# A change to a kernel

A Trainium2 kernel in Tile for eight cores. Each change is traced through the code before it is run; then its result is given, and at the end why.

## The inputs

From the reference program:

~~~python
D_MODEL = 2048
BATCH = 1
SEQ = 512
DEPTH = 2
N_MIXERS = 2
NORM_EPS = 1e-6
ATT_HEADS = 16
ATT_HEAD_DIM = 128
ATT_WIDTH = ATT_HEADS * ATT_HEAD_DIM
IDX_HEADS = 16
IDX_HEAD_DIM = 64
TOPK_MAX = 256
Q_BLOCK = 128
A_IN = 4 * ATT_WIDTH + IDX_HEADS * IDX_HEAD_DIM + IDX_HEAD_DIM + IDX_HEADS
REL_BUCKETS = 32
REL_MAX_DIST = 128
SSM_EXPAND = 2
SSM_INNER = SSM_EXPAND * D_MODEL
SSM_HEAD_DIM = 64
SSM_HEADS = SSM_INNER // SSM_HEAD_DIM
SSM_GROUPS = 8
SSM_STATE = 128
SSM_CONV = 4
SSM_CHUNK = 128
SSM_CONV_CH = SSM_INNER + 2 * SSM_GROUPS * SSM_STATE
B_IN = SSM_INNER + SSM_CONV_CH + SSM_HEADS
N_A_LAYERS = (DEPTH + N_MIXERS - 1) // N_MIXERS
N_B_LAYERS = DEPTH // N_MIXERS
kernel_name = "hybrid_dsa_ssd_interleaved"
_drawn_inputs = setup_float32
def setup_float32(seed: int = 0) -> dict:
    key = jax.random.key(0)
    ks = jax.random.split(key, 16)
    f32 = jnp.float32
    x = jax.random.normal(ks[0], (BATCH, SEQ, D_MODEL), f32)
    norm_w = 1.0 + 0.02 * jax.random.normal(ks[1], (DEPTH, D_MODEL), f32)
    a_w_in = jax.random.normal(ks[2], (N_A_LAYERS, D_MODEL, A_IN), f32) * D_MODEL ** -0.5
    a_w_out = jax.random.normal(ks[3], (N_A_LAYERS, ATT_WIDTH, D_MODEL), f32) * ATT_WIDTH ** -0.5
    rel_bias = 0.5 * jax.random.normal(ks[4], (REL_BUCKETS, ATT_HEADS), f32)
    b_w_in = jax.random.normal(ks[5], (N_B_LAYERS, D_MODEL, B_IN), f32) * D_MODEL ** -0.5
    b_conv_w = jax.random.normal(ks[6], (N_B_LAYERS, SSM_CONV, SSM_CONV_CH), f32) * SSM_CONV ** -0.5
    b_conv_b = 0.01 * jax.random.normal(ks[7], (N_B_LAYERS, SSM_CONV_CH), f32)
    dt0 = jnp.exp(jax.random.uniform(ks[8], (N_B_LAYERS, SSM_HEADS), f32,
                                     math.log(1e-3), math.log(1e-1)))
    b_dt_bias = dt0 + jnp.log(-jnp.expm1(-dt0))
    b_a_log = jnp.log(jax.random.uniform(ks[9], (N_B_LAYERS, SSM_HEADS), f32, 1.0, 16.0))
    b_d = 1.0 + 0.1 * jax.random.normal(ks[10], (N_B_LAYERS, SSM_HEADS), f32)
    b_norm_w = 1.0 + 0.02 * jax.random.normal(ks[11], (N_B_LAYERS, SSM_INNER), f32)
    b_w_out = jax.random.normal(ks[12], (N_B_LAYERS, SSM_INNER, D_MODEL), f32) * SSM_INNER ** -0.5
    final_norm_w = 1.0 + 0.02 * jax.random.normal(ks[13], (D_MODEL,), f32)
    return {"x": x, "norm_w": norm_w, "a_w_in": a_w_in, "a_w_out": a_w_out, "rel_bias": rel_bias,
            "b_w_in": b_w_in, "b_conv_w": b_conv_w, "b_conv_b": b_conv_b, "b_dt_bias": b_dt_bias,
            "b_a_log": b_a_log, "b_d": b_d, "b_norm_w": b_norm_w, "b_w_out": b_w_out,
            "final_norm_w": final_norm_w}
def setup_float32(seed=0):
    import zlib
    import numpy as np
    out = dict(_drawn_inputs(seed))
    spreads = {}
    factors = {'b_conv_b': 5.589, 'b_norm_w': 4.043, 'final_norm_w': 2.774}
    for name, (base, spread) in spreads.items():
        noise = np.random.default_rng([zlib.crc32(name.encode()), seed]).standard_normal(out[name].shape)
        drawn = base * np.exp(spread * noise) if base else spread * noise
        out[name] = __import__('jax').numpy.asarray(drawn.astype(out[name].dtype))
    for name, factor in factors.items():
        out[name] = (out[name] * factor).astype(out[name].dtype)
    return out
def setup_inputs():
    return {k: jnp.asarray(v).astype(jnp.bfloat16) for k, v in setup_float32(0).items()}
~~~

## The kernel

This version passes the check below. Parts that the changes do not touch are left out, as marked.

~~~python
import math
import numpy as np
import ml_dtypes
from concourse import mybir
import concourse.bass as bass
BF = mybir.dt.bfloat16
F32 = mybir.dt.float32
AF = mybir.ActivationFunctionType
ALU = mybir.AluOpType
AX = mybir.AxisListType
NEG = -1e30
EPS = 1e-6
D = 2048
def input_shard_spec():
    a = ("core_a", "core_b", "hbm")
    return {
        "a_w_out": (None, None, a),
        "b_w_out": (None, None, a),
# ... lines 19 to 21 left out
        "b_a_log": (None, a),
        "b_dt_bias": (None, a),
        "final_norm_w": (a,),
    }
class _InOrder:
    def __init__(self, tc, engine):
        self._tc, self._engine = tc, engine
    def __getattr__(self, name):
        fn = getattr(self._engine, name)
        def call(*args, **kw):
            return self._tc.keep_in_program_order(fn(*args, **kw))
        return call
def _tables():
    bf = ml_dtypes.bfloat16
    eye = np.eye(128, dtype=np.float32)
    triu = np.triu(np.ones((128, 128), np.float32))
    q = np.arange(128)[:, None] % 64
    delta = (q == np.arange(64)[None, :]).astype(np.float32)
# ... lines 40 to 45 left out
    cb = np.concatenate([eye, triu, delta], axis=1).astype(bf)
# ... lines 47 to 49 left out
    causal = np.where(half * 256 + u <= 128 * i + p + 112, 0.0, NEG).astype(np.float32)
    return cb, onehot.astype(bf), eye, causal
def kernel(tc, ins, outs):
    nc = tc.nc
# ... lines 54 to 59 stand in the diff
    eye_d = nc.inline_tensor(eye_np, name="tab_eye")
    cau_d = nc.inline_tensor(causal_np, name="tab_causal")
    skew_d = nc.dram_tensor("skew_scratch", [2, 128 * 640], BF)
    x_d = ins["x"][0]
    awi = ins["a_w_in"][0]
    bwi = ins["b_w_in"][0]
    def after(ins_from, trig):
        tc.add_manual_dep(
            ins_from.ins, trig.ins.name,
            mybir.DependencyInfo(mybir.DependencyClass.Sync, mybir.DependencyReason.DATA),
            reason="load behind an exchange")
    from contextlib import ExitStack
    st = ExitStack()
    with st:
        P = st.enter_context(tc.sbuf_pool(name="keep", bufs=1))
        PS = st.enter_context(tc.psum_pool(name="psum", bufs=1))
        def acc(name):
            return PS.tile([128, 512], F32, name=name, tag="acc", bufs=4)
        def sm(name):
            return PS.tile([128, 512], F32, name=name, tag="sm", bufs=2)
        def tp(name):
            return PS.tile([128, 1024], BF, name=name, tag="tp", bufs=2)
        def keep(shape, dt, name, bufs=1, tag=None):
            return P.tile(shape, dt, name=name, tag=tag or name, bufs=bufs)
        pa_cm = tc.sbuf_pool(name="phase_a", bufs=1)
        A = pa_cm.__enter__()
        px_cm = tc.sbuf_pool(name="phase_x", bufs=1)
        X = px_cm.__enter__()
        def at(shape, dt, name, tag=None, bufs=1):
            return A.tile(shape, dt, name=name, tag=tag or name, bufs=bufs)
        def xt_(shape, dt, name, tag=None, bufs=1):
            return X.tile(shape, dt, name=name, tag=tag or name, bufs=bufs)
        iq_all = at([128, 8, 64], BF, "iq_all")
        ik_all = at([128, 8, 64], BF, "ik_all")
        mask_all = at([128, 4, 2, 256], BF, "mask_all")
        oA = [keep([128, 8, 258], BF, f"oA{i}") for i in range(4)]
        hA = [keep([128, 8, 258], BF, f"hA{i}") for i in range(4)]
# ... lines 97 to 112 stand in the diff
        nc.sync.dma_start(out=w_iq[:], in_=awi[:, bass.ds(pid * 128 + 8192, 128)].rearrange("(k p) c -> p k c", p=128))
        w_ik = at([128, 16, 2, 64], BF, "w_ik")
        nc.sync.dma_start(out=w_ik[:, :, 0, :], in_=awi[:, 9216:9280].rearrange("(k p) c -> p k c", p=128))
        w_iw = at([128, 16, 16], BF, "w_iw")
        nc.sync.dma_start(out=w_iw[:], in_=awi[:, 9280:9296].rearrange("(k p) c -> p k c", p=128))
        idf = keep([128, 128], F32, "idf")
# ... lines 119 to 121 left out
        def wA(name, sec):
            t = at([128, 16, 256], BF, name, tag="wA", bufs=3)
            d = nc.sync.dma_start(out=t[:], in_=awi[:, bass.ds(pid * 256 + sec * 2048, 256)].rearrange("(k p) c -> p k c", p=128))
# ... lines 125 to 145 stand in the diff
            nc.vector.tensor_tensor(out=dst[:, f + 1:f + 2], in0=src, in1=dst[:, f:f + 1], op=ALU.subtract)
        def row_of(ps_slice, col, name, eng=None):
            dg = P.tile([128, 128], F32, name=name, tag="diag", bufs=2)
            nc.vector.tensor_scalar(dg[:], idf[:], col, None, op0=ALU.mult)
            PE.matmul(ps_slice, lhsT=onesf[:], rhs=dg[:], start=True, stop=True)
        wps = acc("warm_ps")
        for _ in range(10):
            PE.matmul(wps[:].rearrange("p (a b) -> p a b", a=4), lhsT=oneb[:], rhs=oneb[:].unsqueeze(1).to_broadcast([128, 4, 128]), start=True, stop=True)
        Th = at([128, 2, 512], BF, "Th")
        skews = []
        for h in range(2):
            vr = xt_([128, 640], BF, f"vr{h}")
            p1, p2 = acc("vr1"), sm("vr2")
            lw = relb[:, h:h + 1].to_broadcast([33, 128])
# ... lines 160 to 165 left out
        PE.transpose(nwp[:, 0:16], nw_r[:], idb[0:16, 0:16])
# ... lines 167 to 169 left out
        ss0 = at([128, 4], F32, "ss0")
        for j in range(4):
            for hf in range(2):
                t = PS.tile([128, 1024], BF, name="xtp", tag="acc", bufs=4)
                for k8 in range(8):
                    k = hf * 8 + k8
                    PE.transpose(t[:, k8 * 128:(k8 + 1) * 128], x_n[j][:, k * 128:(k + 1) * 128], idb)
                js = slice(j * 128, (j + 1) * 128)
                nc.vector.tensor_tensor(
                    out=xT[:, hf * 8:hf * 8 + 5, js], in0=t[:, 0:640].rearrange("p (k t) -> p k t", k=5),
                    in1=nw0[:, hf * 8:hf * 8 + 5].unsqueeze(2).to_broadcast([128, 5, 128]), op=ALU.mult)
# ... lines 181 to 189 stand in the diff
        ps = acc("iq_ps")
        for k in range(16):
            PE.matmul(ps[:], lhsT=w_iq[:, k, :], rhs=xT[:, k, :], start=k == 0, stop=k == 15)
        xown = at([128, 16, 2, 4, 16], BF, "xown")
        for e in range(2):
            nc.vector.tensor_copy(xown[:, :, e], xT[:].rearrange("p k (i s t) -> p k i (s t)", i=4, s=8)[:, :, :, bass.ds(pid_v * 16, 16)])
        iqs = at([128, 8, 4, 16], BF, "iqs")
        nc.vector.tensor_copy(iqs[:].rearrange("q s i p -> q i s p"), ps[:].rearrange("q (i s p) -> q i s p", i=4, s=8))
        ps = sm("ik_ps")
        for k in range(16):
# ... lines 200 to 211 stand in the diff
        iw = at([128, 8], F32, "iw")
        iwv = ps[:, 0:16].rearrange("q (r e) -> q r e", e=2)
        nc.vector.tensor_copy(iw[0:64, :], iwv[0:64, :, 0])
        nc.vector.tensor_copy(iw[64:128, :], iwv[64:128, :, 1])
        wd = at([128, 8, 64], BF, "wd")
# ... lines 217 to 226 stand in the diff
            nc.sync.dma_start(out=skew_d[h].rearrange("(p r) -> p r", r=640), in_=skews[h][:])
        w_q, d = wA("w_q", 0)
        after(d, trig_iq)
# ... lines 230 to 232 left out
        with nc.allow_non_contiguous_dma(reason="small vectors"):
            nc.sync.dma_start(out=vb[:, 0:8], in_=ins["b_dt_bias"][0:1, :].to_broadcast([128, 8]))
            nc.sync.dma_start(out=vb[:, 8:16], in_=ins["b_a_log"][0:1, :].to_broadcast([128, 8]))
            nc.sync.dma_start(out=vb[:, 16:272], in_=ins["final_norm_w"][:].unsqueeze(0).to_broadcast([128, 256]))
            for e in range(2):
                nc.sync.dma_start(out=vb[e * 64:(e + 1) * 64, 272:276],
                                  in_=ins["b_d"][0:1, :].rearrange("o (q e) -> o q e", e=2)[:, :, e].to_broadcast([64, 4]))
        xo = keep([128, 4, 256], BF, "xo")
        nc.sync.dma_start(out=xo[:], in_=x_d[:, bass.ds(pid * 256, 256)].rearrange("(j p) c -> p j c", p=128))
        def wB(name, off, n, trig=None):
            t = keep([128, 16, n], BF, name)
            half = 8 if n >= 256 else 16
            for k0 in range(0, 16, half):
                d = nc.sync.dma_start(out=t[:, k0:k0 + half, :], in_=bwi[k0 * 128:(k0 + half) * 128, bass.ds(off, n)].rearrange("(k p) c -> p k c", p=128))
                if trig is not None:
                    after(d, trig)
            return t
# ... lines 250 to 255 left out
        py_cm = tc.sbuf_pool(name="phase_y", bufs=1, reuse_waits="tile")
        Y = py_cm.__enter__()
        def yt(shape, dt, name, tag=None, bufs=1):
            return Y.tile(shape, dt, name=name, tag=tag or name, bufs=bufs)
        rs0 = rsqrt_cols(ss0[:], 4, D, "rs0")
        def proj(w, c, name):
            ps = acc(name)
            for k in range(16):
                PE.matmul(ps[:], lhsT=w[:, k, c * 128:(c + 1) * 128], rhs=xT[:, k, :], start=k == 0, stop=k == 15)
            return ps
        qT = at([128, 2, 512], BF, "qT")
        kT = at([128, 2, 512], BF, "kT")
        sg = keep([128, 2, 512], BF, "sg")
        v_n = keep([128, 4, 256], BF, "v_n")
# ... lines 270 to 276 stand in the diff
            row_of(rrp[:, j * 128:(j + 1) * 128], rs0[:, j:j + 1], f"dg0_{j}")
        rrow = yt([128, 512], F32, "rrow")
        nc.scalar.activation(rrow[:], rrp[:], AF.Copy)
        rrow2 = yt([128, 256], F32, "rrow2")
        nc.vector.tensor_copy(rrow2[0:64, :], rrp[0:64, 0:256])
        nc.vector.tensor_copy(rrow2[64:128, :], rrp[64:128, 256:512])
        scaled(kT[:, 0, :], ps_k0, 1.0)
        for e in range(2):
            nc.vector.tensor_copy(iqd[e * 64:(e + 1) * 64, :, e, :], iq_all[e * 64:(e + 1) * 64, :, :])
        ikT = at([128, 512], BF, "ikT")
        nc.vector.tensor_copy(ikT[:].rearrange("p (i r t) -> p r i t", i=4, r=8), ik_all[:].rearrange("p r (i t) -> p r i t", i=4))
        rel = [yt([128, 512], BF, f"rel{r}", tag="rel", bufs=4) for r in range(8)]
        sc_ps = sm("sc_ps")
# ... lines 290 to 303 left out
        score = yt([128, 256], F32, "score")
        nc.vector.tensor_tensor(out=score[:], in0=sc_ps[:, 0:256], in1=rrow2[:], op=ALU.mult)
        nc.vector.tensor_tensor(out=score[:], in0=score[:], in1=cau[:, bass.ds(112 - pid_v * 16, 256)], op=ALU.add)
        tcol = tp("tcol")
        for c in range(6):
            PE.transpose(tcol[:, c * 8:(c + 1) * 8], rw[:, c * 128:(c + 1) * 128], idb[0:8, 0:8])
        cols = keep([128, 6, 8], F32, "cols")
        nc.scalar.activation(cols[:], tcol[:, 0:48].rearrange("p (c r) -> p c r", c=6), AF.Copy)
        vf = keep([128, 16 + 256 + 4], F32, "vf")
        nc.scalar.activation(vf[:], vb[:], AF.Copy)
        dtb, fnw, dcol = vf[:, 0:8], vf[:, 16:272], vf[:, 272:276]
        arow = keep([128, 8], F32, "arow")
        nc.scalar.activation(arow[:], vf[:, 8:16], AF.Exp)
# ... lines 317 to 332 stand in the diff
            nc.vector.tensor_tensor(out=cand[:, e * 16:e * 16 + 16], in0=Lav[:, e, :],
                                    in1=Lbv[:, 6 - e, 0:16] if e < 7 else Lbv[:, 7, 1:17], op=ALU.min)
        nc.vector.tensor_copy(cand[:, 128:129], Lb[:, 7:8])
        thr = yt([128, 1], F32, "thr")
        nc.vector.tensor_reduce(out=thr[0:64, :], in_=cand[:, 0:129], axis=AX.X, op=ALU.max)
# ... lines 338 to 365 stand in the diff
            for k in range(16):
                PE.matmul(ps[:, 0:256], lhsT=xT[:, k, j * 128:(j + 1) * 128], rhs=w_v[:, k, :], start=k == 0, stop=k == 15)
            nc.scalar.activation(v_n[:, j, :], ps[:, 0:256], AF.Copy, scale=rs0[:, j:j + 1])
        def gproj(j):
            ps = acc("g_ps")
            js = slice(j * 128, (j + 1) * 128)
# ... lines 372 to 374 left out
            gh = yt([128, 2, 128], F32, "gh", bufs=2)
            th = yt([128, 2, 128], F32, "gth", bufs=2)
            nc.vector.scalar_tensor_tensor(gh[:], ps[:, 0:256].rearrange("p (c t) -> p c t", c=2), 0.5,
                                           rrow[:, js].unsqueeze(1).to_broadcast([128, 2, 128]), op0=ALU.mult, op1=ALU.mult)
            nc.scalar.activation(th[:], gh[:], AF.Tanh)
            nc.vector.scalar_tensor_tensor(sg[:, :, js], th[:], 1.0, gh[:], op0=ALU.add, op1=ALU.mult)
        pns = {}
        def logits(i):
            W = (i + 1) * 128
            ts = slice(i * 128, (i + 1) * 128)
            for h in range(2):
                lg = acc("lg")
                PE.matmul(lg[:, 0:W], lhsT=qT[:, h, ts], rhs=kT[:, h, 0:W], start=True, stop=False)
                PE.matmul(lg[:, 0:W], lhsT=idb, rhs=Th[:, h, 512 - W:512], start=False, stop=i == 0)
                if i:
                    PE.matmul(lg[:, 0:W], lhsT=idb, rhs=mask_all[:, i].rearrange("p h f -> p (h f)")[:, 0:W], start=False, stop=True)
                mx = keep([128, 1], F32, f"mx{i}{h}", tag="mx", bufs=4)
                nc.vector.tensor_reduce(out=mx[:], in_=lg[:, 0:W], axis=AX.X, op=ALU.max, negate=True)
                pr = keep([128, 512], BF, f"pr{i}{h}", tag="pr", bufs=2)
                sm_ = keep([128, 1], F32, f"sme{i}{h}", tag="sme", bufs=4)
                nc.scalar.activation(pr[:, 0:W], lg[:, 0:W], AF.Exp, bias=mx[:], accum_out=sm_[:])
                rc = keep([128, 1], F32, f"rc{i}{h}", tag="rc", bufs=4)
                nc.vector.reciprocal(rc[:], sm_[:])
# ... lines 398 to 423 stand in the diff
                o_ = ps[:, j * 128:(j + 1) * 128]
                PE.matmul(o_, lhsT=xo[:, i, j * 128:(j + 1) * 128], rhs=idb, start=True, stop=False)
                for hh in range(16):
                    PE.matmul(o_, lhsT=wo[:, hh, j * 128:(j + 1) * 128],
                                     rhs=oA[i][:, hh // 2, (hh % 2) * 128:(hh % 2 + 1) * 128], start=False, stop=hh == 15)
            hp = P.tile([128, 258], BF, name=f"hp{i}", tag="hp", bufs=2)
            for j in range(2):
                nc.vector.tensor_scalar(hp[:, j * 128:(j + 1) * 128], ps[:, j * 128:(j + 1) * 128], cols[:, j, 6:7], None, op0=ALU.mult)
            sq = P.tile([128, 256], BF, name=f"wsq{i}", tag="wsq", bufs=2)
# ... lines 433 to 457 stand in the diff
        vproj(3)
        gproj(3)
# ... lines 460 to 462 left out
        Bp = st.enter_context(tc.sbuf_pool(name="phase_b", bufs=1, reuse_waits="tile"))
        def bt(shape, dt, name, bufs=2, tag=None):
# ... lines 465 to 471 stand in the diff
        sd = bt([128, 8, 64], F32, "sd", 1)
        T = [dict() for _ in range(4)]
        def gathered_rs(buf, f, width, name):
# ... lines 475 to 483 stand in the diff
            return ps
        def projx(i):
            t = T[i]
# ... lines 487 to 495 stand in the diff
            rp = sm("rb_ps")
            row_of(rp[:, 0:128], rs[:, 0:1], f"dg1_{i}")
            rb = t["rb"] = bt([128, 128], F32, "rb")
            nc.scalar.activation(rb[:], rp[:, 0:128], AF.Copy)
            d0 = bt([128, 8], F32, "d0")
            nc.vector.scalar_tensor_tensor(d0[:], pd[:, 0:8], rs[:, 0:1], dtb, op0=ALU.mult, op1=ALU.add)
            dt = t["dt"] = bt([128, 8], F32, "dt")
            nc.scalar.activation(dt[:], d0[:], AF.Softplus)
            dA = bt([128, 8], F32, "dA")
            nc.vector.tensor_tensor(out=dA[:], in0=dt[:], in1=arow[:], op=ALU.mult)
            hi = t["hi"] = bt([128, 8], BF, "hi")
            nc.vector.tensor_copy(hi[:], dA[:])
            lo = t["lo"] = bt([128, 8], BF, "lo")
            nc.vector.tensor_tensor(out=lo[:], in0=dA[:], in1=hi[:], op=ALU.subtract)
# ... lines 510 to 521 stand in the diff
            thz = bt([128, 4, 128], F32, "thz", tag="thc")
            nc.scalar.activation(thz[:], zz[:], AF.Tanh)
            sz = t["sz"] = bt([128, 4, 128], BF, "sz")
            nc.vector.scalar_tensor_tensor(sz[:], thz[:], 1.0, zz[:], op0=ALU.add, op1=ALU.mult)
        def conv(i):
            t = T[i]
            xc, hi, lo = t["xc"], t["hi"], t["lo"]
            pc = sm("acs_ps")
            PE.matmul(pc[:, 0:8], lhsT=triu, rhs=hi[:], start=True, stop=False)
            PE.matmul(pc[:, 0:8], lhsT=triu, rhs=lo[:], start=False, stop=True)
            nacs = bt([128, 8], F32, "nacs")
            nc.vector.tensor_scalar(nacs[:], pc[:, 0:8], -1.0, None, op0=ALU.mult)
            xs = t["xs"] = bt([128, 6, 128], BF, "xs")
            for cs in ((4, 5), (0, 1, 2, 3)):
                ps = acc("cv_ps")
# ... lines 537 to 543 stand in the diff
                pv_ = ps[:, 0:n * 128].rearrange("p (c t) -> p c t", c=n)
                nc.scalar.activation(thc[:, 0:n, :], pv_, AF.Tanh)
                nc.vector.scalar_tensor_tensor(xs[:, cs[0]:cs[-1] + 1, :], thc[:, 0:n, :], 1.0, pv_, op0=ALU.add, op1=ALU.mult)
            E = t["E"] = bt([128, 8, 128], BF, "E", 1)
            Eo = t["Eo"] = bt([128, 8, 128], BF, "Eo", 1)
            cd = t["cd"] = bt([128, 8], F32, "cd")
            for q in range(2):
                R = acc("R_ps")
                for hh in range(4):
                    h = q * 4 + hh
                    o_ = R[:, hh * 128:(hh + 1) * 128]
                    PE.matmul(o_, lhsT=hi[:, h:h + 1].to_broadcast([128, 128]), rhs=triu, start=True, stop=False)
                    PE.matmul(o_, lhsT=lo[:, h:h + 1].to_broadcast([128, 128]), rhs=triu, start=False, stop=True)
                Rv = R[:].rearrange("p (h t) -> p h t", h=4)
# ... lines 558 to 565 left out
        def turn(i):
            t = T[i]
            xs = t["xs"]
            xtp = t["xtp"] = tp("xs_t")
            for c in range(5):
                PE.transpose(xtp[:, c * 128:(c + 1) * 128], xs[:, c, :], idb)
            xt = t["xt"] = bt([128, 8, 64], BF, "xt")
            nc.vector.tensor_tensor(out=xt[:], in0=xtp[:, 0:512].rearrange("p (h c) -> p h c", h=8),
                                    in1=t["dt"][:].unsqueeze(2).to_broadcast([128, 8, 64]), op=ALU.mult)
            pcb = sm("cb_ps")
            PE.matmul(pcb[:, 0:128], lhsT=xs[:, 4, :], rhs=xs[:, 5, :], start=True, stop=True)
            cbm = t["cbm"] = bt([128, 128], BF, "cbm")
            nc.scalar.activation(cbm[:], pcb[:, 0:128], AF.Copy)
        def ssd(i):
            t = T[i]
            xs, E, Eo, xtp, xt, cbm = t["xs"], t["E"], t["Eo"], t["xtp"], t["xt"], t["cbm"]
            Gm = bt([128, 8, 128], BF, "Gm", 1)
            nc.vector.tensor_tensor(out=Gm[:], in0=E[:], in1=cbm[:].unsqueeze(1).to_broadcast([128, 8, 128]), op=ALU.mult)
            if i:
                Ch = bt([128, 8, 128], BF, "Ch", 1)
                nc.vector.tensor_tensor(out=Ch[:], in0=Eo[:], in1=xs[:, 5, :].unsqueeze(1).to_broadcast([128, 8, 128]), op=ALU.mult)
                stb = T[i - 1]["stb"]
            y = acc("y_ps")
            for c in range(4):
                PE.matmul(y[:, c * 128:(c + 1) * 128], lhsT=dsk[:, c, :], rhs=xs[:, c, :], start=c == 0, stop=False)
            for h in range(8):
                o_ = y[(h % 2) * 64:(h % 2 + 1) * 64, (h // 2) * 128:(h // 2 + 1) * 128]
                PE.matmul(o_, lhsT=xt[:, h, :], rhs=Gm[:, h, :], start=False, stop=i == 0 and h > 5)
                if i:
# ... lines 595 to 628 stand in the diff
            ps = T[i]["ob"]
            for kt in range(k0, k1):
                PE.matmul(ps[:, 0:256], lhsT=uA[i][:, kt // 4, (kt % 4) * 128:(kt % 4 + 1) * 128], rhs=wob[:, kt, :], start=kt == 0, stop=kt == 31)
        def out_b(i):
            rs = gathered_rs(uA[i], 512, 4096, f"rs2_{i}")
            ps = T[i]["ob"]
            x2 = bt([128, 256], F32, "x2", 1)
            nc.vector.scalar_tensor_tensor(x2[:], ps[:, 0:256], rs[:, 0:1], xnat[i][:], op0=ALU.mult, op1=ALU.add)
            fp = bt([128, 258], BF, "fp")
            ssf = bt([128, 1], F32, "ssf")
            sqo = bt([128, 256], BF, "sqo", 1)
# ... lines 640 to 684 stand in the diff
        out_b(3)
        final(2)
        final(3)
        st_cc.__exit__(None, None, None)
~~~

## The check

Each version is built for the chip and then run in the instruction-level simulator with its race detector on. The run must end, and the outputs must be finite and agree with the reference within bounds. A version can fail by a data race, a semaphore race, a deadlock, NaN or inf, wrong values, a read of memory that it has not written, or a refusal by the build. The simulator fills memory that was never written with NaN and refuses most reads of bytes that still belong to an earlier tile. Tile gives a tile its slot at its first write; tiles of one tag take their slots in the order in which the code first writes them, while other ready work may be reordered; a deadlock over slots is found when the kernel is built.

## Change 1, to the kernel above

~~~diff
--- before.py
+++ after.py
@@ -54,6 +54,7 @@
     G = [list(range(8))]
     PE = _InOrder(tc, nc.tensor)
     AC = _InOrder(tc, nc.scalar)
+    GP = _InOrder(tc, nc.gpsimd)
     cb_np, oh_np, eye_np, causal_np = _tables()
     cb_d = nc.inline_tensor(cb_np, name="tab_cb")
     oh_d = nc.inline_tensor(oh_np, name="tab_oh")
@@ -97,16 +98,16 @@
         x_n = [xt_([128, 2048], BF, f"x_n{j}") for j in range(4)]
         cb = keep([128, 320], BF, "cb")
         nc.sync.dma_start(out=cb[:], in_=cb_d[:, :])
-        for j in range(4):
-            nc.sync.dma_start(out=x_n[j][:], in_=x_d[j * 128:(j + 1) * 128, :])
-        idb, triu, delta = cb[:, 0:128], cb[:, 128:256], cb[:, 256:320]
-        nw_r = xt_([16, 128], BF, "nw_r")
-        nc.sync.dma_start(out=nw_r[:], in_=ins["norm_w"][0].rearrange("(k p) -> k p", p=128))
         relb = xt_([33, 2], BF, "relb")
         nc.vector.memset(relb[:], NEG)
         nc.sync.dma_start(out=relb[0:32, :], in_=ins["rel_bias"][:, :])
         onehot = xt_([33, 640], BF, "onehot")
         nc.sync.dma_start(out=onehot[:], in_=oh_d[:, :])
+        nw_r = xt_([16, 128], BF, "nw_r")
+        nc.sync.dma_start(out=nw_r[:], in_=ins["norm_w"][0].rearrange("(k p) -> k p", p=128))
+        for j in range(4):
+            nc.sync.dma_start(out=x_n[j][:], in_=x_d[j * 128:(j + 1) * 128, :])
+        idb, triu, delta = cb[:, 0:128], cb[:, 128:256], cb[:, 256:320]
         pid = nc.sync.partition_id()
         pid_v = nc.vector.partition_id()
         w_iq = xt_([128, 16, 128], BF, "w_iq")
@@ -125,21 +126,20 @@
             return t, d
         w_k, _ = wA("w_k", 1)
         rw = at([8, 768], BF, "rw")
-        nc.gpsimd.memset(rw[:], 0.0)
+        GP.memset(rw[:], 0.0)
         cw_d, cbias_d = ins["b_conv_w"][0], ins["b_conv_b"]
-        brow = keep([1, 6, 128], BF, "brow")
         vb = at([128, 16 + 256 + 4], BF, "vb")
         onesf = keep([128, 128], F32, "onesf")
-        nc.gpsimd.memset(onesf[:], 1.0)
+        GP.memset(onesf[:], 1.0)
         oneb = keep([128, 128], BF, "oneb")
         nc.vector.memset(oneb[:], 1.0)
         mhalf = keep([128, 4], F32, "mhalf")
-        nc.gpsimd.memset(mhalf[:], -0.5)
+        GP.memset(mhalf[:], -0.5)
         def rsqrt_cols(ss, n, width, name):
             t = P.tile([128, 4], F32, name=name + "_m", tag="rs_m", bufs=4)
-            nc.gpsimd.tensor_scalar(t[:, 0:n], ss, 1.0 / width, EPS, op0=ALU.mult, op1=ALU.add)
+            GP.tensor_scalar(t[:, 0:n], ss, 1.0 / width, EPS, op0=ALU.mult, op1=ALU.add)
             r = P.tile([128, 4], F32, name=name, tag="rs_r", bufs=16)
-            nc.gpsimd.tensor_tensor(out=r[:, 0:n], in0=t[:, 0:n], in1=mhalf[:, 0:n], op=ALU.pow)
+            GP.tensor_tensor(out=r[:, 0:n], in0=t[:, 0:n], in1=mhalf[:, 0:n], op=ALU.pow)
             return r
         def put_sum(dst, f, src):
             nc.vector.tensor_copy(dst[:, f:f + 1], src)
@@ -181,9 +181,17 @@
                 for k8 in range(5, 8):
                     k = hf * 8 + k8
                     AC.activation(xT[:, k, js], t[:, k8 * 128:(k8 + 1) * 128], AF.Copy, scale=nw0[:, k:k + 1])
-        nc.gpsimd.tensor_copy(w_ik[:, :, 1, :], w_ik[:, :, 0, :])
-        for j in range(4):
+        GP.tensor_copy(w_ik[:, :, 1, :], w_ik[:, :, 0, :])
+        for j in range(1, 4):
             AC.activation(x_n[j][:], x_n[j][:], AF.Square, accum_out=ss0[:, j:j + 1])
+        nc.vector.tensor_tensor_reduce(out=x_n[0][:], in0=x_n[0][:], in1=x_n[0][:], scale=1.0, scalar=0.0,
+                                       op0=ALU.mult, op1=ALU.add, accum_out=ss0[:, 0:1])
+        def send(dst, src, sem, wait=True, **kw):
+            inc = cc.remote_dma_broadcast_einops(dst, src, remote_sem=cc.sems[sem], **kw)
+            tc.keep_in_program_order(cc.last_trigger)
+            if wait:
+                cc.wait_inc(cc.sems[sem], inc, acquire=[dst])
+            return cc.last_trigger
         st_cc = tc.collective(replica_groups=G, sems=11,
                               shared_outs=[iq_all[:], ik_all[:], mask_all[:]] + [t[:] for t in oA] + [t[:] for t in hA])
         cc = st_cc.__enter__()
@@ -200,12 +208,8 @@
             PE.matmul(ps[:, 0:64], lhsT=w_ik[:, k].rearrange("p e c -> p (e c)"), rhs=xown[:, k, 0].rearrange("p i t -> p (i t)"), start=k == 0, stop=k == 15)
         iks = at([128, 64], BF, "iks")
         nc.vector.tensor_copy(iks[:], ps[:, 0:64])
-        inc = cc.remote_dma_broadcast_einops(
-            iq_all[:], iqs[:].rearrange("q s i p -> q s (i p)"), remote_sem=cc.sems[0], rearrange="R q S f -> S q R f")
-        cc.wait_inc(cc.sems[0], inc, acquire=[iq_all[:]])
-        inc = cc.remote_dma_broadcast_einops(ik_all[:], iks[:], remote_sem=cc.sems[10], repeat="R p f -> S p R f")
-        cc.wait_inc(cc.sems[10], inc, acquire=[ik_all[:]])
-        trig_iq = cc.last_trigger
+        send(iq_all[:], iqs[:].rearrange("q s i p -> q s (i p)"), 0, rearrange="R q S f -> S q R f")
+        trig_iq = send(ik_all[:], iks[:], 10, repeat="R p f -> S p R f")
         ps = sm("iw_ps")
         for k in range(16):
             PE.matmul(ps[:, 0:16], lhsT=xown[:, k].rearrange("p e i t -> p (e i t)"), rhs=w_iw[:, k, :], start=k == 0, stop=k == 15)
@@ -217,10 +221,10 @@
         nc.vector.tensor_tensor(out=wd[:], in0=delta.unsqueeze(1).to_broadcast([128, 8, 64]),
                                 in1=iw[:].unsqueeze(2).to_broadcast([128, 8, 64]), op=ALU.mult)
         iqd = at([128, 8, 2, 64], BF, "iqd")
-        nc.gpsimd.memset(iqd[:], 0.0)
+        GP.memset(iqd[:], 0.0)
         for lo, off, n in ((0, pid * 512, 512), (512, pid * 128 + 4096, 128), (640, pid * 128 + 5120, 128)):
             nc.sync.dma_start(out=rw[0:4, lo:lo + n], in_=cw_d[:, bass.ds(off, n)])
-            nc.sync.dma_start(out=brow[:, lo // 128:(lo + n) // 128, :], in_=cbias_d[:, bass.ds(off, n)].rearrange("o (c p) -> o c p", p=128))
+            nc.sync.dma_start(out=rw[4:5, lo:lo + n], in_=cbias_d[:, bass.ds(off, n)])
         nc.sync.dma_start(out=rw[5:6, 0:512], in_=ins["b_norm_w"][:, :])
         nc.sync.dma_start(out=rw[6:7, 0:256], in_=ins["norm_w"][1:2, bass.ds(pid * 256, 256)])
         for h in range(2):
@@ -270,7 +274,7 @@
         def scaled(dst, ps, scale):
             tmp = yt([128, 512], F32, "ptmp", bufs=2)
             nc.scalar.activation(tmp[:], ps[:], AF.Copy, scale=scale)
-            nc.gpsimd.tensor_tensor(out=dst, in0=tmp[:], in1=rrow[:], op=ALU.mult)
+            GP.tensor_tensor(out=dst, in0=tmp[:], in1=rrow[:], op=ALU.mult)
         ps_k0 = proj(w_k, 0, "k_ps")
         rrp = sm("rrp")
         for j in range(4):
@@ -317,16 +321,24 @@
         nc.scalar.activation(arow[:], arow[:], AF.Copy, scale=-1.0)
         La = yt([64, 128], F32, "La")
         Lb = yt([64, 136], F32, "Lb")
-        nc.gpsimd.memset(Lb[:, 128:136], 3e38)
+        GP.memset(Lb[:, 128:136], 3e38)
         work = yt([128, 256], F32, "work")
-        for r in range(16):
-            m8 = yt([128, 8], F32, f"m8_{r}", tag="m8", bufs=6)
-            src_ = score if r == 0 else work
-            nc.vector.max(m8[:], src_[:])
-            if r < 15:
-                nc.vector.match_replace(out=work[:], in_to_replace=m8[:], in_values=src_[:], imm_value=-3e38)
-            nc.gpsimd.tensor_copy(La[:, r * 8:r * 8 + 8], m8[0:64, :])
-            nc.gpsimd.tensor_copy(Lb[:, (15 - r) * 8:(16 - r) * 8], m8[64:128, :])
+        def rounds(r0, r1):
+            for r in range(r0, r1):
+                m8 = yt([128, 8], F32, f"m8_{r}", tag="m8", bufs=16)
+                src_ = score if r == 0 else work
+                nc.vector.max(m8[:], src_[:])
+                if r < 15:
+                    nc.vector.match_replace(out=work[:], in_to_replace=m8[:], in_values=src_[:], imm_value=-3e38)
+                GP.tensor_copy(La[:, r * 8:r * 8 + 8], m8[0:64, :])
+                GP.tensor_copy(Lb[:, (15 - r) * 8:(16 - r) * 8], m8[64:128, :])
+        rounds(0, 4)
+        scaled(kT[:, 1, :], proj(w_k, 1, "k_ps"), 1.0)
+        rounds(4, 9)
+        scaled(qT[:, 0, :], proj(w_q, 0, "q_ps"), 128 ** -0.5)
+        rounds(9, 14)
+        scaled(qT[:, 1, :], proj(w_q, 1, "q_ps"), 128 ** -0.5)
+        rounds(14, 16)
         cand = yt([64, 132], F32, "cand")
         Lav, Lbv = La[:].rearrange("p (r e) -> p e r", e=8), Lb[:].rearrange("p (r e) -> p e r", e=8)
         for e in range(8):
@@ -338,28 +350,23 @@
         nc.vector.tensor_copy(thr[64:128, :], thr[0:64, :])
         msk = yt([128, 256], BF, "msk")
         nc.vector.tensor_scalar(msk[:], score[:], thr[:], NEG, op0=ALU.is_lt, op1=ALU.mult)
-        scaled(kT[:, 1, :], proj(w_k, 1, "k_ps"), 1.0)
-        for c in range(2):
-            scaled(qT[:, c, :], proj(w_q, c, "q_ps"), 128 ** -0.5)
         inc = 0
         for hf in range(2):
             inc += cc.remote_dma_broadcast_einops(mask_all[:, :, hf, :], msk[hf * 64:hf * 64 + 64, :], remote_sem=cc.sems[1],
                                                   repeat="R (i p) f -> S (R p) i f", sizes={"i": 4, "p": 16})
         cc.wait_inc(cc.sems[1], inc, acquire=[mask_all[:]])
+        tc.keep_in_program_order(cc.last_trigger)
         trig_m = cc.last_trigger
-        with tc.issue_after(trig_m.ins):
-            dcv = keep([128, 6, 4, 128], BF, "dcv")
-            dsk = keep([128, 4, 128], BF, "dsk")
-            for c in (4, 5, 0, 1, 2, 3):
-                for k in range(4):
-                    nc.gpsimd.tensor_scalar(dcv[:, c, k, :], idb, cols[:, c, k:k + 1], 0.5, op0=ALU.mult, op1=ALU.mult)
-            for c in range(4):
-                nc.gpsimd.tensor_scalar(dsk[:, c, :], idb, dcol[:, c:c + 1], 1.0, op0=ALU.mult, op1=ALU.mult)
-            mneg = keep([128, 128], BF, "mneg")
-            nc.gpsimd.tensor_scalar(mneg[:], triu, 1.0, -NEG, op0=ALU.subtract, op1=ALU.mult)
-            nc.gpsimd.tensor_scalar(brow[:], brow[:], 0.5, 1.0, op0=ALU.mult, op1=ALU.mult)
+        dcv = keep([128, 6, 5, 128], BF, "dcv")
+        dsk = keep([128, 4, 128], BF, "dsk")
+        for c in (4, 5, 0, 1, 2, 3):
+            for k in range(5):
+                GP.tensor_scalar(dcv[:, c, k, :], idb, cols[:, c, k:k + 1], 0.5, op0=ALU.mult, op1=ALU.mult)
+        for c in range(4):
+            GP.tensor_scalar(dsk[:, c, :], idb, dcol[:, c:c + 1], 1.0, op0=ALU.mult, op1=ALU.mult)
+        mneg = keep([128, 128], BF, "mneg")
+        GP.tensor_scalar(mneg[:], triu, 1.0, -NEG, op0=ALU.subtract, op1=ALU.mult)
         wBC = wB("wBC", pid * 128 + 9216, 128, trig_m)
-        wBz = wB("wBz", pid * 512, 512, trig_m)
         wBd = wB("wBd", pid * 8 + 10240, 8, trig_m)
         def vproj(j):
             ps = acc("v_ps")
@@ -398,26 +405,27 @@
                 pn = keep([128, 512], BF, f"pn{i}{h}", tag="pn", bufs=4)
                 nc.vector.tensor_scalar(pn[:, 0:W], pr[:, 0:W], rc[:], None, op0=ALU.mult)
                 pns[i, h] = pn
-        def pv(i):
+        pTs = {}
+        def pvt(i):
             W = (i + 1) * 128
-            ts = slice(i * 128, (i + 1) * 128)
-            op = keep([128, 256], BF, f"op{i}", tag="op", bufs=2)
-            pTs = []
             for h in range(2):
                 pt = tp("ptp")
                 for b in range(i + 1):
                     PE.transpose(pt[:, b * 128:(b + 1) * 128], pns[i, h][:, b * 128:(b + 1) * 128], idb)
                 pT = keep([128, 512], BF, f"pT{i}{h}", tag="pT", bufs=2)
                 nc.scalar.activation(pT[:, 0:W], pt[:, 0:W], AF.Copy)
-                pTs.append(pT)
+                pTs[i, h] = pT
+        def pv(i):
+            ts = slice(i * 128, (i + 1) * 128)
+            op = keep([128, 256], BF, f"op{i}", tag="op", bufs=2)
             for h in range(2):
                 o = sm("o_ps")
                 for b in range(i + 1):
-                    PE.matmul(o[:, 0:128], lhsT=v_n[:, b, h * 128:(h + 1) * 128], rhs=pTs[h][:, b * 128:(b + 1) * 128], start=b == 0, stop=b == i)
+                    PE.matmul(o[:, 0:128], lhsT=v_n[:, b, h * 128:(h + 1) * 128], rhs=pTs[i, h][:, b * 128:(b + 1) * 128], start=b == 0, stop=b == i)
                 nc.vector.tensor_tensor(out=op[:, h * 128:(h + 1) * 128], in0=o[:, 0:128], in1=sg[:, h, ts], op=ALU.mult)
-            inc = cc.remote_dma_broadcast_einops(oA[i][:, :, 0:256], op[:], remote_sem=cc.sems[2 + i], repeat="R p f -> S p R f")
-            cc.wait_inc(cc.sems[2 + i], inc, acquire=[oA[i][:, :, 0:256]])
+            return send(oA[i][:, :, 0:256], op[:], 2 + i, repeat="R p f -> S p R f")
         xnat = [keep([128, 256], BF, f"xnat{i}") for i in range(4)]
+        wos = {}
         def wout(i):
             ps = acc("wo_ps")
             for j in range(2):
@@ -433,25 +441,32 @@
             nc.scalar.activation(sq[:], ps[:, 0:256], AF.Square)
             xb = P.tile([128, 256], BF, name=f"xb{i}", tag="xb", bufs=2)
             nc.scalar.activation(xb[:], ps[:, 0:256], AF.Copy)
+            wos[i] = hp, sq, xb
+        def wout_fin(i):
+            hp, sq, xb = wos[i]
             s1 = sm("ss_ps")
             for j in range(2):
                 PE.matmul(s1[:, 0:1], lhsT=sq[:, j * 128:(j + 1) * 128], rhs=oneb[:, 0:1], start=j == 0, stop=j == 1)
             put_sum(hp, 256, s1[:, 0:1])
-            inc = cc.remote_dma_broadcast_einops(hA[i][:], hp[:], remote_sem=cc.sems[6 + i], repeat="R p f -> S p R f")
-            cc.wait_inc(cc.sems[6 + i], inc, acquire=[hA[i][:]])
+            send(hA[i][:], hp[:], 6 + i, repeat="R p f -> S p R f")
             xt = tp("xbt")
             for j in range(2):
                 PE.transpose(xt[:, j * 128:(j + 1) * 128], xb[:, j * 128:(j + 1) * 128], idb)
             nc.scalar.activation(xnat[i][:], xt[:, 0:256], AF.Copy)
         logits(0)
         vproj(0)
+        pvt(0)
         gproj(0)
-        pv(0)
+        trig_o = pv(0)
+        wBz = wB("wBz", pid * 512, 512, trig_o)
         vproj(1)
         gproj(1)
         logits(1)
         wout(0)
         vproj(2)
+        wout_fin(0)
+        trig_h = cc.last_trigger
+        pvt(1)
         gproj(2)
         pv(1)
         logits(2)
@@ -465,7 +480,7 @@
             return Bp.tile(shape, dt, name=name, tag=tag or name, bufs=bufs)
         wob = bt([128, 32, 256], BF, "wob", 1)
         for k0 in range(0, 32, 8):
-            nc.sync.dma_start(out=wob[:, k0:k0 + 8, :], in_=ins["b_w_out"][0, k0 * 128:(k0 + 8) * 128, :].rearrange("(k p) c -> p k c", p=128))
+            after(nc.sync.dma_start(out=wob[:, k0:k0 + 8, :], in_=ins["b_w_out"][0, k0 * 128:(k0 + 8) * 128, :].rearrange("(k p) c -> p k c", p=128)), trig_h)
         uA = [bt([128, 8, 514], BF, f"uA{i}", 1) for i in range(4)]
         fA = oA
         state = bt([128, 8, 64], F32, "state", 1)
@@ -475,9 +490,11 @@
             s = bt([128, 4], F32, name + "_s", 1)
             nc.vector.tensor_reduce(out=s[:, 0:1], in_=buf[:, :, f:f + 2], axis=AX.XY, op=ALU.add)
             return rsqrt_cols(s[:, 0:1], 1, width, name)
-        def group(i, specs, name):
+        def group(i, specs, name, mid=None):
             ps = acc(name)
             for c, (w, c0) in enumerate(specs):
+                if c == 2 and mid is not None:
+                    mid()
                 for k in range(16):
                     PE.matmul(ps[:, c * 128:(c + 1) * 128], lhsT=w[:, k, c0:c0 + 128],
                                      rhs=hA[i][:, k // 2, (k % 2) * 128:(k % 2 + 1) * 128], start=k == 0, stop=k == 15)
@@ -487,9 +504,9 @@
             rs = gathered_rs(hA[i], 256, D, f"rs1_{i}")
             xc = t["xc"] = bt([128, 6, 131], BF, "xc")
             if i == 0:
-                nc.gpsimd.memset(xc[:, :, 0:3], 0.0)
+                GP.memset(xc[:, :, 0:3], 0.0)
             else:
-                nc.gpsimd.tensor_copy(xc[:, :, 0:3], T[i - 1]["xc"][:, :, 128:131])
+                GP.tensor_copy(xc[:, :, 0:3], T[i - 1]["xc"][:, :, 128:131])
             pd = sm("dt_ps")
             for k in range(16):
                 PE.matmul(pd[:, 0:8], lhsT=hA[i][:, k // 2, (k % 2) * 128:(k % 2 + 1) * 128], rhs=wBd[:, k, :], start=k == 0, stop=k == 15)
@@ -510,12 +527,14 @@
             pg = group(i, [(wBB, 0), (wBC, 0)], "bc_ps")
             nc.vector.tensor_tensor(out=xc[:, 4:6, 3:131], in0=pg[:, 0:256].rearrange("p (c t) -> p c t", c=2),
                                     in1=rb[:].unsqueeze(1).to_broadcast([128, 2, 128]), op=ALU.mult)
+        def projxx(i):
+            xc, rb = T[i]["xc"], T[i]["rb"]
             pg = group(i, [(wBx, c * 128) for c in range(4)], "x_ps")
             nc.vector.tensor_tensor(out=xc[:, 0:4, 3:131], in0=pg[:].rearrange("p (c t) -> p c t", c=4),
                                     in1=rb[:].unsqueeze(1).to_broadcast([128, 4, 128]), op=ALU.mult)
-        def projz(i):
+        def projz(i, mid=None):
             t = T[i]
-            pg = group(i, [(wBz, c * 128) for c in range(4)], "z_ps")
+            pg = group(i, [(wBz, c * 128) for c in range(4)], "z_ps", mid)
             zz = bt([128, 4, 128], F32, "zz", 1)
             nc.vector.scalar_tensor_tensor(zz[:], pg[:].rearrange("p (c t) -> p c t", c=4), 0.5,
                                            t["rb"][:].unsqueeze(1).to_broadcast([128, 4, 128]), op0=ALU.mult, op1=ALU.mult)
@@ -537,7 +556,7 @@
                 n = len(cs)
                 for q, c in enumerate(cs):
                     o_ = ps[:, q * 128:(q + 1) * 128]
-                    PE.matmul(o_, lhsT=brow[:, c, :], rhs=oneb[0:1, :], start=True, stop=False)
+                    PE.matmul(o_, lhsT=dcv[:, c, 4, :], rhs=oneb[:], start=True, stop=False)
                     for k in range(4):
                         PE.matmul(o_, lhsT=dcv[:, c, k, :], rhs=xc[:, c, k:k + 128], start=False, stop=k == 3)
                 thc = bt([128, 4, 128], F32, "thc")
@@ -595,34 +614,33 @@
                     PE.matmul(o_, lhsT=stb[:, h, :], rhs=Ch[:, h, :], start=False, stop=h > 5)
             u0 = bt([128, 4, 128], BF, "u0", 1)
             nc.vector.tensor_tensor(out=u0[:], in0=y[:].rearrange("p (c t) -> p c t", c=4), in1=t["sz"][:], op=ALU.mult)
-            sq = bt([128, 4, 128], BF, "usq", 1)
+            sq = t["sq"] = bt([128, 4, 128], BF, "usq", 1)
             nc.scalar.activation(sq[:], u0[:], AF.Square)
-            up = bt([128, 514], BF, "up")
+            up = t["up"] = bt([128, 514], BF, "up")
             for c in range(4):
                 nc.vector.tensor_scalar(up[:, c * 128:(c + 1) * 128], u0[:, c, :], cols[:, c, 5:6], None, op0=ALU.mult)
-            s1 = sm("uss_ps")
-            for c in range(4):
-                PE.matmul(s1[:, 0:1], lhsT=sq[:, c, :], rhs=oneb[:, 0:1], start=c == 0, stop=c == 3)
-            put_sum(up, 512, s1[:, 0:1])
-            t["up"] = up
             if i < 3:
                 Bn = bt([128, 128], BF, "Bn")
                 nc.scalar.activation(Bn[:], xtp[:, 512:640], AF.Copy)
                 xd = bt([128, 8, 64], BF, "xd", 1)
-                nc.gpsimd.tensor_tensor(out=xd[:], in0=xt[:], in1=E[:, :, 127].unsqueeze(2).to_broadcast([128, 8, 64]), op=ALU.mult)
+                GP.tensor_tensor(out=xd[:], in0=xt[:], in1=E[:, :, 127].unsqueeze(2).to_broadcast([128, 8, 64]), op=ALU.mult)
                 S = sm("S_ps")
                 PE.matmul(S[:], lhsT=Bn[:], rhs=xd[:].rearrange("p h c -> p (h c)"), start=True, stop=True)
                 Sv = S[:].rearrange("p (h c) -> p h c", h=8)
                 if i == 0:
                     nc.vector.tensor_copy(state[:], Sv)
                 else:
-                    nc.gpsimd.tensor_tensor(out=sd[:], in0=state[:], in1=t["cd"][:].unsqueeze(2).to_broadcast([128, 8, 64]), op=ALU.mult)
+                    GP.tensor_tensor(out=sd[:], in0=state[:], in1=t["cd"][:].unsqueeze(2).to_broadcast([128, 8, 64]), op=ALU.mult)
                     nc.vector.tensor_tensor(out=state[:], in0=Sv, in1=sd[:], op=ALU.add)
                 stb = t["stb"] = bt([128, 8, 64], BF, "stb")
                 nc.scalar.activation(stb[:], state[:], AF.Copy)
-        def usend(i):
-            inc = cc.remote_dma_broadcast_einops(uA[i][:], T[i]["up"][:], remote_sem=cc.sems[i], repeat="R p f -> S p R f")
-            cc.wait_inc(cc.sems[i], inc, acquire=[uA[i][:]])
+        def ssd_fin(i):
+            sq, up = T[i]["sq"], T[i]["up"]
+            s1 = sm("uss_ps")
+            for c in range(4):
+                PE.matmul(s1[:, 0:1], lhsT=sq[:, c, :], rhs=oneb[:, 0:1], start=c == 0, stop=c == 3)
+            put_sum(up, 512, s1[:, 0:1])
+            send(uA[i][:], up[:], i, repeat="R p f -> S p R f")
         def out_mm(i, k0, k1):
             if k0 == 0:
                 T[i]["ob"] = acc("ob_ps")
@@ -640,45 +658,54 @@
             nc.scalar.activation(sqo[:], x2[:], AF.Square, accum_out=ssf[:])
             nc.vector.tensor_tensor(out=fp[:, 0:256], in0=x2[:], in1=fnw, op=ALU.mult)
             put_sum(fp, 256, ssf[:])
-            inc = cc.remote_dma_broadcast_einops(fA[i][:], fp[:], remote_sem=cc.sems[4 + i], repeat="R p f -> S p R f")
-            cc.wait_inc(cc.sems[4 + i], inc, acquire=[fA[i][:]])
+            send(fA[i][:], fp[:], 4 + i, repeat="R p f -> S p R f")
         def final(i):
             rs = gathered_rs(fA[i], 256, D, f"rs3_{i}")
             o = bt([128, 8, 256], BF, "o", 1)
             a, b = (3, 6) if i == 3 else (0, 8)
             if a:
                 nc.vector.tensor_scalar(o[:, 0:a, :], fA[i][:, 0:a, 0:256], rs[:, 0:1], None, op0=ALU.mult)
-                nc.gpsimd.tensor_scalar(o[:, b:8, :], fA[i][:, b:8, 0:256], rs[:, 0:1], 1.0, op0=ALU.mult, op1=ALU.mult)
+                GP.tensor_scalar(o[:, b:8, :], fA[i][:, b:8, 0:256], rs[:, 0:1], 1.0, op0=ALU.mult, op1=ALU.mult)
             nc.scalar.activation(o[:, a:b, :], fA[i][:, a:b, 0:256], AF.Copy, scale=rs[:, 0:1])
             nc.sync.dma_start(out=outs[0][0, i * 128:(i + 1) * 128, :], in_=o[:].rearrange("p r c -> p (r c)"))
         wout(1)
+        pvt(2)
+        projx(0)
+        wout_fin(1)
         pv(2)
-        projx(0)
-        pv(3)
+        projxx(0)
+        pvt(3)
+        projz(0, lambda: pv(3))
         wout(2)
-        projz(0)
         conv(0)
+        wout_fin(2)
         wout(3)
+        turn(0)
+        projx(1)
+        wout_fin(3)
         st_cc.__exit__(None, None, None)
         st_cc = tc.collective(replica_groups=G, sems=8, shared_outs=[t[:] for t in uA] + [t[:] for t in fA])
         cc = st_cc.__enter__()
-        turn(0)
-        projx(1)
+        projxx(1)
         ssd(0)
-        usend(0)
         for i in range(1, 4):
-            projz(i)
+            projz(i, lambda: ssd_fin(i - 1))
             conv(i)
-            out_mm(i - 1, 0, 16 if i == 3 else 32)
-            turn(i)
             if i < 3:
+                out_mm(i - 1, 0, 32)
+                turn(i)
                 out_b(i - 1)
                 projx(i + 1)
+                projxx(i + 1)
+                ssd(i)
             else:
-                out_mm(2, 16, 32)
+                out_mm(2, 0, 20)
+                turn(3)
+                ssd(3)
+                out_mm(2, 20, 26)
+                ssd_fin(3)
+                out_mm(2, 26, 32)
                 out_b(2)
-            ssd(i)
-            usend(i)
             if i > 1:
                 final(i - 2)
         out_mm(3, 0, 32)
~~~

### Trace

1. Hunks in order.
 - `GP = _InOrder(tc, nc.gpsimd)`: GpSimd operations join a program-order chain.
 - Load order: `relb`, `onehot`, `nw_r` now come before `x_n`.
 - `brow` goes; GpSimd memsets and `rsqrt_cols` use `GP`.
 - Sum of squares of `x_n[0]` moves to VectorE; a `send` helper is added.
 - iq/ik exchanges use `send` on sems 0 and 10.
 - Conv bias goes to `rw[4:5]`.
 - `scaled` uses `GP`; top-k is split into `rounds`, with `m8` bufs 6 to 16 and projections k1, q0, q1 between.
 - `dcv` becomes `[128,6,5,128]`; `issue_after` goes; `wBz` moves behind `trig_o`.
 - `pv` splits into `pvt`/`pv` (tags `tp`, `pT`), `wout` into `wout`/`wout_fin` (`hp`, `wsq`, `xb`).
 - `wob` waits on `trig_h`; `group` gains `mid`; `projx` splits off `projxx`.
 - Conv bias matmul uses `dcv[:, c, 4, :]` and `oneb`; `ssd`/`usend` become `ssd`/`ssd_fin`; the main sequence is rearranged.

2. Bias path. Who writes `cols[:, c, 4]`? `GP.memset(rw[:], 0.0)` fills 8 rows. Loads then write row 4 at columns 0:512, 512:640 and 640:768, which is all 768. Both sides of `rw[4:5, lo:lo + n]` and `cbias_d[:, bass.ds(off, n)]` are [1, n]. Six transposes put row 4 at `tcol[:, c*8+4]`, and the copy to `cols` keeps it as index 4. Rows 5 and 6 keep their readers `cols[:, c, 5:6]` and `cols[:, j, 6:7]`.

3. Bias value. `for k in range(5)` writes `dcv[:, c, 4, :] = idb * bias * 0.5`. The matmul with `rhs=oneb[:]` gives out[p,t] = sum over k of diag[k,p]*1 = 0.5*bias[p]. The old form scaled `brow` by 0.5 and used K=1 with a row of ones, so the value is the same. `oneb` is fully set to 1.0. `start=True` still opens each column group after the previous group has stopped; the Trainium skill (PSUM) says the start flag clears bits over the bank but not data, so finished columns survive.

4. Space. `brow` cost 6*128*2 = 1536 B per partition; `dcv` grows from 6144 to 7680 B, also 1536. Net zero in the same pool. `m8` grows by ten 32 B tiles, 320 B.

5. `tensor_tensor_reduce` on `x_n[0]`. Both inputs are the same SBUF tile, so the start quadrants agree. Output equals input element for element. `accum_out=ss0[:, 0:1]` is F32, and columns 1 to 3 still come from ScalarE through `range(1, 4)`, so all four columns exist before `rsqrt_cols(ss0[:], 4, ...)`. PE transposes of `x_n[0]` are written earlier, so Tile holds the overwrite behind them. The call's signature appears in no other printed line, so a small refusal risk remains.

6. `send` and `cc`. It is defined before `cc = st_cc.__enter__()`, but the name is read at call time. Sems of the first collective: 0, 10, 1, 2..5, 6..9, which is 11. Second: `i` and `4 + i`, which is 8. Each gets one exchange (sem 1 sums two increments), so no wait can be met by another's increment. `wout_fin(3)` precedes `st_cc.__exit__`, and `ssd_fin(0)` first runs inside `projz(1, ...)`, after the second enter. The wait follows every trigger as before.

7. Does the chain on GpSimd close a cycle? Operations waiting for remote data are the `rsqrt_cols` calls and `final`'s `GP.tensor_scalar`. `projx(0)` waits for hA[0], triggered in `wout_fin(0)`, earlier on every core. `projx(1)` follows `wout_fin(1)`; `out_b(i-1)` follows `ssd_fin(i-1)`; `out_b(2)` follows `ssd_fin(2)` in `projz(3)`; `final(i-2)` follows `out_b(i-2)`. Each wait is for a send written earlier in the same program. No cycle there.

8. Removing `issue_after`. Could the 34 `dcv`/`dsk` operations delay the mask trigger? `tc.keep_in_program_order(cc.last_trigger)` is written before them, so the chain keeps the last mask trigger first. Delay would be harmless to values in any case.

9. Rounds. r = 0 reads `score`, r = 1..15 read `work`, `match_replace` runs for r < 15; the ranges 0-4, 4-9, 9-14, 14-16 cover 16. The offset `(15 - r) * 8` covers Lb 0:128, and 128:136 is set to 3e38. The interposed `scaled` calls read `rrow`, written before. `ptmp` has two slots, each freed by its GP multiply, in order. `w_k` is still released by `proj(w_k, 1)`.

10. `pT`, bufs 2. Is a slot wanted while its reader is still to come? Order: pvt(0), pv(0); pvt(1), pv(1); pvt(2), pv(2); pvt(3), pv(3). Each pair is read before the next pair is written. `pn`, bufs 4: logits(2) takes the slots of pn0, read by pvt(0), which is earlier. The place of `logits(3)` lies in lines left out; pvt(3) comes where old `pv(3)` did, later if anything.

11. `hp`, `wsq`, `xb`, bufs 2: wout(1), fin(1), wout(2), fin(2), wout(3), fin(3). At most one is open. `tp`, bufs 2: `xbt` of fin(2), then `xs_t` of turn(0), held until `Bn` in ssd(0), then `xbt` of fin(3) in the other slot. `xs_t` of turn(1) follows ssd(0). No slot cycle closes.

12. `mid`. `z_ps` is one `acc` tile; groups c = 0, 1 are finished when `mid()` runs, and pv(3) or ssd_fin uses `sm` tiles, other banks. In `projz(0)`, pv(3) needs `pTs[3, h]` from the line above, and `v_n`/`sg` of block 3 are written by vproj(3)/gproj(3). The lambda runs at once, so `i - 1` is the current value.

13. `xc` split. The halo copy in projx(i) reads columns 128:131 of all six channels of block i-1. projxx(0) precedes projx(1), projxx(1) precedes projx(2), and projxx(2) precedes projx(3). conv(i) follows projxx(i): conv(0) after projxx(0), conv(1) after projxx(1). `hi`, `lo`, `dt`, `rb` have two slots; projx(2) takes block 0's after turn(0), conv(0) and projz(0).

14. `ssd`, one-slot tiles. `usq`: ssd(1) comes after ssd_fin(0). `E`: conv(1) comes after ssd(0). `up` has two slots. `put_sum(up, 512, ...)` writes columns 512 and 513 before `send` of all 514, so nothing unwritten is sent.

15. Accumulation of `ob`. For i = 3: kt 0-20, 20-26, 26-32, with `k0 == 0` allocating once and stop at 31. Between them y_ps and the `sm` tiles use other slots; four `acc` slots suffice. uA[2] was sent in projz(3).

16. Loads. `wBz` waits on `trig_o` and is read first in projz(0). `wob` waits on `trig_h`, set after `wout_fin(0)`, and is read first in out_mm(0). Both triggers precede their readers and need neither load.

17. Second collective. `fA = oA`: the last read of oA is wout(3), written before the exit, as are all first-collective sends. First fA send is out_b(0), after the second enter.

18. Weighing. No fault was met. The riskiest new access is the conv bias read through `cols[:, c, 4]`; it closes on `nc.sync.dma_start(out=rw[4:5, lo:lo + n], ...)` together with `for k in range(5)`. What remains is the VectorE reduce's acceptance and a build-time cycle from the new chain, neither supported by a printed line. The forecast is a pass.

Verdict before the run: it passes the check (chance of passing: 84 in 100).

### Result

The version deadlocked.

~~~text
concourse.bass_interp.DeadlockException: Deadlock detected!
Core 0, ins I-683, InstRemoteDMABroadcastHostgenTriggerAnt from kernel.py::355 deadlocked waiting for instruction I-684, InstRemoteWaitInc from kernel.py::357 to start in instruction I-683
Core 0, ins I-684, InstRemoteWaitInc from kernel.py::357 deadlocked waiting for instruction I-683, InstRemoteDMABroadcastHostgenTriggerAnt from kernel.py::355 to complete in instruction I-684
Core 0, ins I-687, InstTensorScalarPtr from kernel.py::32 deadlocked waiting for instruction I-684, InstRemoteWaitInc from kernel.py::357 to start in instruction I-687
Core 0, ins I-688, InstTensorScalarPtr from kernel.py::32 deadlocked waiting for instruction I-687, InstTensorScalarPtr from kernel.py::32 to start in instruction I-688
Core 0, ins I-689, InstTensorScalarPtr from kernel.py::32 deadlocked waiting for instruction I-688, InstTensorScalarPtr from kernel.py::32 to start in instruction I-689
Core 0, ins I-694, InstTensorScalarPt
~~~

## Trying a fix

The message is a two-instruction ring on core 0. I-683 is a broadcast trigger from line 355, the mask exchange on `cc.sems[1]`; it waits for I-684 to start. I-684, the `cc.wait_inc` of line 357, waits for I-683 to complete. I-687 to I-689, from line 32, are `GP` operations stuck behind I-684; the rest is cut off. So the wait stands ahead of its own trigger. The change set this off with `tc.keep_in_program_order(cc.last_trigger)` on line 358, after the wait was recorded, so the trigger likely took its place in the kept order behind the wait. `send` makes the same call before its wait. The repair fixes each trigger's place before the wait; inside the loop both halves get it. All other sends printed in the change go through `send`, so no other place has this slip.

~~~diff
--- before.py
+++ after.py
@@ -355,6 +355,6 @@
             inc += cc.remote_dma_broadcast_einops(mask_all[:, :, hf, :], msk[hf * 64:hf * 64 + 64, :], remote_sem=cc.sems[1],
                                                   repeat="R (i p) f -> S (R p) i f", sizes={"i": 4, "p": 16})
+            tc.keep_in_program_order(cc.last_trigger)
         cc.wait_inc(cc.sems[1], inc, acquire=[mask_all[:]])
-        tc.keep_in_program_order(cc.last_trigger)
         trig_m = cc.last_trigger
         dcv = keep([128, 6, 5, 128], BF, "dcv")
~~~

Both mask triggers are now kept when they are created, before the wait on line 357 exists, as in `send`, so the wait can no longer precede the trigger whose completion it needs. The count `inc`, the semaphore and the buffers stay the same, and no space is added. The first half's trigger precedes the second's, which matches their order in the code. A later fault could have been hidden by this early deadlock, since the whole schedule after it has not run. Chance of passing: 80 in 100.

The patched version passed the check.

The run confirms that placing both calls of `tc.keep_in_program_order` ahead of the mask wait cures the fault for the check. It does not show whether the first half needs its own call, as no run had that line alone, and the patched version was not run on a chip. Nothing of change 1 is given up. The first trigger is now kept too, behind the kept work before it and before the second trigger; the try named only the second of these orders. Both follow the code. No other printed place needs mending.

## Why change 1 failed

The deciding rule is that `tc.keep_in_program_order` orders its argument from the point of the call, behind what was already traced there, and not from where the trigger was made. It is read off the message and fits the passing run; the builder's source is not printed. The wait runs nothing by default, so the cycle is one of ordering only. Before the change no trigger was kept at this place, and `tc.issue_after(trig_m.ins)` only put later work behind it.

On a chip. The build stops while the instructions are being ordered, so no program exists and nothing reaches a chip.

The trace in hindsight. Step 8 went wrong. It quoted `tc.keep_in_program_order(cc.last_trigger)` and checked only that it precedes the `dcv` writes; it did not look at the line above, `cc.wait_inc(cc.sems[1], inc, acquire=[mask_all[:]])`.

The diff itself showed the difference from `send`. Step 6 passed over it with "The wait follows every trigger as before", true of the tracing order but silent on where the new call stands. Step 7 looked for cycles only through arriving data, not through the ordering edges that the new calls add. Its list of GpSimd operations that wait for remote data is also too short: the halo copies `GP.tensor_copy(xc[:, :, 0:3], T[i - 1]["xc"][:, :, 128:131])` read values computed from `hA`, so they wait for it as well, and the copies of `m8` into `La` and `Lb` read values computed from `iq_all` and `ik_all`, though none of this had a part in the deadlock.

Step 18 is also false in saying that a cycle from the new chain has no printed line behind it. Its other worry, the acceptance of `tensor_tensor_reduce`, is settled by the patched version, which keeps that call and passed. The byte counts of step 4 and the 34 operations of step 8 recount correctly. The trace named no second fault, and the run showed none.

To carry over. When a change pins an already traced trigger with `tc.keep_in_program_order`, check that the call stands before the `cc.wait_inc` that depends on that trigger, and compare each hand-written exchange with the helper that does the same.
